# A change to a kernel

A Trainium2 kernel in raw Bass. Each change is traced through the code before it is run; then its result is given, and at the end why.

## The inputs

From the reference program:

~~~python
D_MODEL = 2048
BATCH = 1
SEQ = 256
DEPTH = 2
PLE_DIM = 256
N_EVEN = (DEPTH + 1) // 2
N_ODD = DEPTH // 2
CHUNK = 64
CONV_W = 4
EPS = 1e-6
A_DK = 128
A_WIDTH = D_MODEL // 2
A_HEADS = A_WIDTH // A_DK
A_DV = A_WIDTH // A_HEADS
A_QK = A_HEADS * A_DK
B_WIDTH = D_MODEL // 2
B_BLOCK = 128
B_BLOCKS = B_WIDTH // B_BLOCK
LRU_C = 8.0
C_DK = 128
C_DV = 256
C_WIDTH = D_MODEL
C_HEADS = C_WIDTH // C_DV
C_QK = C_HEADS * C_DK
EVEN_IN = 2 * A_QK + 2 * A_WIDTH + 2 * B_WIDTH
EVEN_MIX = A_WIDTH + B_WIDTH
ODD_IN = 2 * C_QK + 3 * C_WIDTH + 2 * C_HEADS
ODD_MIX = C_WIDTH
N_EVEN_2 = (DEPTH + 1) // 2
N_ODD_2 = DEPTH // 2
N_MEM = 256
ROPE_THETA = 500000.0
ROT_FRAC = 4
Q_BLOCK = 128
MLA_HEADS = 8
MLA_Q_RANK = 512
MLA_KV_RANK = 256
MLA_NOPE = 128
MLA_ROPE = 64
MLA_V = 128
MOBA_HEADS = 8
MOBA_DH = 128
MOBA_BLOCK = 256
MOBA_TOPK = 3
MOBA_QCHUNK = 32
SWA_HEADS = 16
SWA_KV_HEADS = 2
SWA_DH = 64
SWA_WINDOW = 128
DIL_HEADS = 6
DIL_DH = 128
MEM_HEADS = 4
MEM_DH = 128
def setup_inputs(seed=0):
    out = dict(first_inputs(seed))
    for name, value in second_inputs(seed + 1).items():
        if name != "x":
            out[name + "_2"] = value
    return out
def setup_inputs(seed=0):
    import zlib
    import numpy as np
    out = dict(_drawn_inputs(seed))
    spreads = {}
    factors = {'e_norm': 4.604,
     'a_lb_logits': 8.0,
     'a_norm': 7.356,
     'b_conv_b': 3.951,
     'b_b_r': 8.0,
     'b_b_i': 8.0,
     'o_norm': 5.548,
     'c_conv_b': 8.0,
     'c_b_i': 8.0,
     'c_norm': 8.0,
     'ple_norm': 4.487,
     'ev_norm_g_2': 8.0,
     'ev_q_norm_g_2': 8.0,
     'ev_kv_norm_g_2': 8.0,
     'ev_mem_norm_g_2': 8.0,
     'od_norm_g_2': 8.0,
     'od_sinks_2': 48.776,
     'od_mem_norm_g_2': 8.0,
     'final_norm_g_2': 7.852}
    for name, (base, spread) in spreads.items():
        noise = np.random.default_rng([zlib.crc32(name.encode()), seed]).standard_normal(out[name].shape)
        drawn = base * np.exp(spread * noise) if base else spread * noise
        out[name] = __import__('jax').numpy.asarray(drawn.astype(out[name].dtype))
    for name, factor in factors.items():
        out[name] = (out[name] * factor).astype(out[name].dtype)
    return out
~~~

## The kernel

This version passes the check below. Parts that the changes do not touch are left out, as marked.

~~~python
import numpy as np
T = 256
P = 128
D = 2048
KD = D // P
EPS = 1e-6
SLOTS = 4
RAW_SLOTS = 8
CELLS_MAX = 4
PACKED = P // 2
NEG = -1.0e30
def stage_table():
# ... lines 13 to 52 left out
def unit_cells(blocks, nb):
    n = 2 if blocks < 16 else 8 if blocks == 16 else 10
    small, more = divmod(blocks, n)
# ... lines 56 to 77 left out
        self.name, self.x, self.blocks, self.pairs, self.nb = row[:5]
# ... lines 79 to 131 left out
def build(nc, A, out):
# ... lines 133 to 138 left out
    ADD, SUB, MUL, MAX = ALU.add, ALU.subtract, ALU.mult, ALU.max
# ... lines 140 to 142 left out
    with ctx:
        def sb(name, shape, dt=F32):
            return ctx.enter_context(nc.sbuf_tensor(name, shape, dt))
        def sem(name):
            return ctx.enter_context(nc.semaphore(name))
        with nc.sbuf_tensor("oa", [P, 32, T], F32) as oa:
            pass
        xa = sb("xa", [P, 16, 2 * T], F32R)
        with nc.sbuf_tensor("ob", [P, 40, T], F32) as ob:
            pass
        xb = sb("xb", [P, 20, 2 * T], F32R)
        with nc.sbuf_tensor("os", [P, 12, T], F32) as os:
# ... lines 155 to 162 left out
        tb = sb("tb", [P, 2, T])
# ... lines 164 to 172 left out
        small = sb("small", [P, 64])
# ... lines 174 to 181 left out
        ps = ctx.enter_context(nc.psum_tensor("ps", [P, 8, 512], F32))
# ... lines 183 to 187 left out
        def spare(bank):
            return ps[:, bank, :].rearrange("p (a b) -> p a b", b=T)
        sq_next, sq_second = spare(4), spare(5)
        def level_sums(g):
            return ob[:, 8:14, :].rearrange("p a b -> p (a b)") if g == 0 else (
# ... lines 193 to 199 left out
        def wide(ap, n):
            return ap.unsqueeze(2).to_broadcast([P, n, T])
        def along(ap, n):
            return ap.unsqueeze(1).to_broadcast([P, n, T])
        x_loaded = [sem(f"x_loaded{i}") for i in range(8)]
        gain_loaded, ident_loaded = sem("gain_loaded"), sem("ident_loaded")
        cols_loaded, consts_loaded = sem("cols_loaded"), sem("consts_loaded")
        unit_loaded = [sem(f"unit_loaded{i}") for i in range(RAW_SLOTS)]
        act_rounded, unit_used = sem("act_rounded"), sem("unit_used")
        lo_pool, lo_dve = sem("lo_pool"), sem("lo_dve")
        pair_out = sem("pair_out")
        x_ready = sem("x_ready")
        sq_ready, sq_added, sums_ready = sem("sq_ready"), sem("sq_added"), sem("sums_ready")
        sq_folded = sem("sq_folded")
        var_ready, std_ready = sem("var_ready"), sem("std_ready")
        rs_ready, turned_ready, rst_ready = sem("rs_ready"), sem("turned_ready"), sem("rst_ready")
        dve_step, act_step = sem("dve_step"), sem("act_step")
        ones_set = sem("ones_set")
        stream_loaded = [sem("stream_loaded0"), sem("stream_loaded1")]
# ... lines 219 to 227 stand in the diff
        lr_conv, lr_w, lr_pre, lr_act, lr_x = (
            sem("lr_conv"), sem("lr_w"), sem("lr_pre"), sem("lr_act"), sem("lr_x"))
        lr_th, lr_a, lr_sq, lr_fix, lr_root, lr_u = (
            sem("lr_th"), sem("lr_a"), sem("lr_sq"), sem("lr_fix"), sem("lr_root"), sem("lr_u"))
        y_gate, y_done = sem("y_gate"), sem("y_done")
        g_sig = sem("g_sig")
        gained, new_h, hi_ready, gate_sum, gate_sig, h_gained = (
            sem("gained"), sem("new_h"), sem("hi_ready"), sem("gate_sum"), sem("gate_sig"), sem("h_gained"))
        cv_pre, cv_sig, cv_done = sem("cv_pre"), sem("cv_sig"), sem("cv_done")
        mg_split = sem("mg_split")
        mg_in, mg_exp, mg_lf, mg_g, mg_gcols, mg_max = (
            sem("mg_in"), sem("mg_exp"), sem("mg_lf"), sem("mg_g"), sem("mg_gcols"), sem("mg_max"))
        ml_s, ml_mask, ml_e, ml_p, ml_o, ml_h, ml_sums, ml_var, ml_std = (
            sem("ml_s"), sem("ml_mask"), sem("ml_e"), sem("ml_p"), sem("ml_o"), sem("ml_h"),
            sem("ml_sums"), sem("ml_var"), sem("ml_std"))
        ml_sq, ml_sq_sum, ml_den = sem("ml_sq"), sem("ml_sq_sum"), sem("ml_den")
        rope_loaded, kpe_ready = sem("rope_loaded"), sem("kpe_ready")
        at_s, at_neg, at_e, at_p, at_turned, at_pt, at_o, at_done = (
            sem("at_s"), sem("at_neg"), sem("at_e"), sem("at_p"), sem("at_turned"), sem("at_pt"), sem("at_o"),
            sem("at_done"))
# ... lines 248 to 254 left out
        for name, squares, additions in (("x", 8, 7), ("ple0", 8, 7), ("h1", 8, 7), ("mem", 8, 7), ("ple1", 8, 7),
                                         ("first", 16, 14), ("cq", 2, 1), ("ckv", 1, 0), ("x3", 8, 7), ("last", 8, 6)):
# ... lines 257 to 261 left out
        ZX_AT, ZX_END, n = {}, {}, 0
        for slot in range(18):
# ... lines 264 to 278 left out
        class Steps:
            def __init__(self, eng, s):
                self.eng, self.s, self.n = eng, s, 0
            def post(self, ins):
                self.n = self.n + 1
                ins.then_inc(self.s, 1)
            def wait(self):
                self.eng.wait_ge(self.s, self.n)
            def __call__(self, ins):
                self.post(ins)
                self.wait()
        loop_first = [0]
        def pairs_loop(eng, count, body, first=0, steps=None, per=0, turn=2):
# ... lines 292 to 331 left out
        def wait_lo(eng, st, p, q, back=0):
# ... lines 333 to 338 left out
            last = st.pairs - 1
# ... lines 340 to 343 left out
            eng.wait_ge(lo_dve if mine else lo_pool, (p + before) * each + (count - last * each))
        block = ctx.enter_context(nc.Block())
        @block.sync
        def _(sp):
            def load(st):
                wd = A["w_" + st.name]
                def pair(p, par, units=None):
                    for q in units or range(st.upp):
                        at = sum(st.sizes[:q])
                        slot, _, n, unit, _ = unit_of(st, p, par, q)
# ... lines 354 to 358 left out
                        sp.dma_start(raw[:, slot, 0:n], src[:, at:at + n]).then_inc(unit_loaded[slot], 16)
# ... lines 360 to 391 left out
        def _(pool):
            def split(st):
                def pair(p, par, units=None):
                    for q in units or range(st.upp):
                        if (not isinstance(p, int) or p >= st.lo_from) and q in st.lo_dve:
                            continue
                        at, slot, n, unit, _ = unit_of(st, p, par, q)
# ... lines 399 to 420 left out
                def sigmoid_zb(c):
                    zb = ob[:, 32 + 2 * c:34 + 2 * c, :]
                    pool.wait_ge(z_sig, 2 + c // 2)
                    nc.gpsimd.tensor_tensor(zb, zb, ob[:, 28 + 2 * c:30 + 2 * c, :] if c < 2 else
                                            ob[:, 12 + 2 * c:14 + 2 * c, :], MUL).then_inc(z_pool, 1)
# ... lines 426 to 438 left out
        def _(pe):
            mm = nc.tensor.matmul
            def product(st, p, par, new=None, units=None):
# ... lines 442 to 457 left out
                for q in units:
                    cells, slot = st.cells(p, q), unit_of(st, p, par, q)[1]
# ... lines 460 to 508 left out
            def sums(name):
                acc, half = square_sums(name)
# ... lines 511 to 513 left out
                mm(ps[:, 7, half * T:half * T + T], ones[:, :], acc[:, 0, :], start=True, stop=True).then_inc(sums_ready, 1)
# ... lines 515 to 530 left out
            def lru_gates(n):
# ... lines 532 to 538 left out
                for j in range(2):
                    wt = (gs, pt)[j][:, :, :, :].rearrange("p a b c -> p (a b c)")
                    ins = mm(ps[:, 4 + n % 4, j * T:(j + 1) * T], wt[:, n * P:(n + 1) * P], ob[:, n, :],
# ... lines 542 to 555 left out
            def head_sums(c):
                pe.wait_ge(hn_gate, c + 1)
                if c >= 2:
                    pe.wait_ge(hn_mix, c + 1)
                for j in range(2):
                    ins = mm(ps[:, HN_BANK[c], j * T:(j + 1) * T], ones[:, :], w[:, 8 + 2 * c + j, :],
                             start=True, stop=True)
                ins.then_inc(hn_sums, 1)
            for g in range(2):
                for level in range(9):
                    n = 9 * g + level
# ... lines 567 to 577 stand in the diff
                        if level < 8:
                            for tt in range(2):
                                c, size, half = hd * T + tt * P, 2 ** level, P // 2
                                bank, at = 4 + c // 512, c % 512
                                if level == 0:
                                    ins = mm(ps[:, bank, at:at + P], k_[:, hd, tt * P:(tt + 1) * P],
                                             q_[:, hd, tt * P:(tt + 1) * P], start=True, stop=True)
                                elif level == 7:
                                    ins = mm(ps[0:half, bank, at + half:at + P], k_[:, hd, tt * P:tt * P + half],
                                             q_[:, hd, tt * P + half:(tt + 1) * P], start=True, stop=True)
                                else:
                                    for side in range(2):
                                        here = slice(side * half, (side + 1) * half)
                                        to = ps[here, bank, at + side * half:at + (side + 1) * half]
                                        queries = q_[:, hd, tt * P + side * half:tt * P + (side + 1) * half]
                                        to, queries = (ap.rearrange("p (n s) -> p n s", s=size)[:, :, size // 2:size]
                                                       for ap in (to, queries))
                                        ins = mm(to, k_[:, hd, tt * P + side * half:tt * P + (side + 1) * half], queries,
                                                 start=True, stop=True)
                                        if (hd, tt, side) == (3, 1, 0):
                                            ins.then_inc(hg_lv_out, 1)
                        else:
                            ins = mm(ps[:, 4, hd * P:(hd + 1) * P], k_[:, hd, 0:P], q_[:, hd, P:T],
                                     start=True, stop=True)
                    ins.then_inc(hg_lv_out, 1 if 1 <= level <= 6 else 2)
                    if n == 17:
                        head_sums(0)
                    for k, (p, q) in enumerate(ZX_AT[n]):
                        product(zx, p, p % 2, units=(q,))
                        if n == 17 and k == 0:
                            pe.wait_ge(hg_masked, 18)
                            head_sums(1)
                pe.wait_ge(hg_masked, 9 * g + 9)
# ... lines 611 to 662 left out
            def ml_scores(hd):
# ... lines 664 to 668 left out
                mm(ps[:, 5, :], rows_of[:, hd:hd + 1].to_broadcast([P, P]), gm_parts, start=True, stop=True).then_inc(ml_s, 1)
# ... lines 670 to 738 left out
            def attend(couples, gate, a, values_ready, memory_ready=None):
                def chunk(c):
                    p, first, last = gate_chunk(couples, c)
# ... lines 742 to 744 left out
                for c, heads in enumerate(couples):
# ... lines 746 to 748 left out
                    else:
                        p, _, last = gate_chunk(couples, c)
# ... lines 751 to 784 left out
            for b in range(2):
                pe.wait_ge(sq_ready, NORMS["last"][2] + b)
# ... lines 787 to 789 left out
        def _(act):
# ... lines 791 to 800 left out
            def rounded(st, p, q, par=None):
                at, slot, n, unit, loads = unit_of(st, p, par, q)
# ... lines 803 to 805 left out
                if st.packed:
                    af(packed_halves(slot)[0], raw[:, at, 0:n].rearrange("p (c n) -> p c n", n=PACKED),
                       ACT.Copy).then_inc(act_rounded, 1)
                    return
                af(w_hi[:, slot, 0:n], raw[:, at, 0:n], ACT.Copy).then_inc(act_rounded, 1)
# ... lines 811 to 849 left out
            def round_h(name, update, j, par, gain):
# ... lines 851 to 858 left out
                if gain is None:
                    af(x[:, ds(j * 2, 2), 0:T], hp, ACT.Copy).then_inc(hi_ready, 1)
                else:
                    for b in range(2):
                        ins = af(x[:, ds(j * 2 + b, 1), 0:T], hp[:, b:b + 1, :], ACT.Copy,
                                 scale=cols[:, ds(j * 2 + (COL_AT[gain] + b), 1)])
# ... lines 865 to 867 left out
            def gain_stream(name, j, par, src, gain):
                if not (isinstance(j, int) and j < 2):
                    act.wait_ge(x_ready, j + (XR[name] - 1))
                for b in range(2):
                    ins = af(spare(5 - par)[:, b, :], src[:, b, :], ACT.Copy,
                             scale=cols[:, ds(j * 2 + (COL_AT[gain] + b), 1)])
# ... lines 874 to 885 left out
            def x_norm(k):
                j = k - 7
                if 0 <= j < 8:
                    if j > 2:
                        act.wait_ge(sq_added, j - 2)
                    af(spare(6 + j % 2) if j else sq_sum, h[:, 2 * j:2 * j + 2, :], ACT.Square).then_inc(sq_ready, 1)
# ... lines 892 to 899 left out
            def lru_sigmoids(n):
# ... lines 901 to 904 left out
                af(ob[:, 8 + n, :], pre[:, 0:T], ACT.Sigmoid, bias=col("b_b_r", 1, n)).then_inc(lr_act, 1)
                af(pre[:, T:2 * T], pre[:, T:2 * T], ACT.Sigmoid, bias=col("b_b_i", 1, n)).then_inc(lr_act, 1)
            def ein_behind(p, par, q):
                if (p, q) == (2, 2):
                    root("x", RS_LAYER)
                if (p, q) == (3, 1):
                    act.wait_ge(par_in, 1)
                    af(small[:, 0:24], small[:, 0:24], ACT.Exp).then_inc(par_exp, 1)
# ... lines 913 to 915 left out
                if p == 9:
                    r = ob[:, 8 + q, :]
# ... lines 918 to 921 left out
                    af(ps[:, 4 + q // 2, q % 2 * T:(q % 2 + 1) * T], r, ACT.Tanh,
                       scale=small[:, 40 + q:41 + q]).then_inc(lr_th, 1)
                    act.wait_ge(lr_th, q + 1)
                    af(r, r, ACT.Exp, scale=small[:, 48 + q:49 + q]).then_inc(lr_a, 1)
                if p == 10:
                    c = q % 4
                    if q < 4:
                        act.wait_ge(lr_a, 2 * c + 2)
                        af(ob[:, 24 + 2 * c:26 + 2 * c, :], ob[:, 8 + 2 * c:10 + 2 * c, :], ACT.Square).then_inc(lr_sq, 1)
                    else:
                        act.wait_ge(lr_fix, c + 1)
                        af(ps[:, 4 + c, :], ps[:, 4 + c, :], ACT.Sqrt).then_inc(lr_root, 1)
                if p == 11 and q < 4:
                    act.wait_ge(lr_u, q + 1)
                    act.wait_ge(pair_out, STORED["ein"] + 8)
# ... lines 937 to 946 stand in the diff
                    act.wait_ge(pair_out, STORED["ein"] + 9 + c)
# ... lines 948 to 963 stand in the diff
                act.wait_ge(hg_o, g + 1)
                for k in range(2):
                    af(w[:, 8 + 4 * g + 2 * k:10 + 4 * g + 2 * k, :], spare(6 + k), ACT.Square).then_inc(hn_gate, 1)
            def y_high(src, c, k):
                af(xb[:, 2 * k:2 * k + 2, 0:T], src, ACT.Copy).then_inc(y_hi, 1)
            def head_roots(c):
                r = w[:, 8 + 2 * c:10 + 2 * c, :]
                act.wait_ge(hn_sums, c + 1)
                step(af(r, spare(HN_BANK[c]), ACT.Abs_reciprocal_sqrt, bias=small[:, 56:57], scale=1.0 / P))
                af(roots_squared(c), r, ACT.Square).then_inc(hn_std, 1)
            def keep_ple0(p):
                st = ST["ple0"]
                act.wait_ge(unit_used, st.unit0 + (p + 1) * st.upp)
                act.wait_ge(pair_out, st.pair0 + p)
                af(ob[:, 2 * p + 24:2 * p + 26, :], one_bank(st, p), ACT.Copy).then_inc(pair_out, 1)
            def ple_unit(p):
                rounded(ple0, p, 0)
            for slot in range(18):
# ... lines 982 to 989 stand in the diff
                        act.wait_ge(z_dve, 1)
                        af(ob[:, 16:20, :], ob[:, 36:40, :], ACT.Sigmoid).then_inc(z_sig, 1)
                        y_high(w[:, 32:34, :], 0, 0)
# ... lines 993 to 999 stand in the diff
                        y_high(w[:, 34:36, :], 1, 1)
                if slot == 4:
                    act.wait_ge(pair_out, STORED["einz"] + 2)
                    af(ob[:, 16:20, :], w[:, 24:28, :], ACT.Sigmoid).then_inc(z_sig, 1)
                if slot == 10:
                    act.wait_ge(pair_out, STORED["einz"] + 4)
                    af(ob[:, 28:32, :], ob[:, 32:36, :], ACT.Sigmoid).then_inc(z_sig, 1)
            act.wait_ge(pair_out, STORED["einz"] + 7)
            act.wait_ge(z_pool, 3)
            af(ob[:, 28:30, :], w[:, 28:30, :], ACT.Sigmoid).then_inc(z_sig, 1)
# ... lines 1010 to 1017 left out
            af(ob[:, 30:32, :], w[:, 30:32, :], ACT.Sigmoid).then_inc(z_sig, 1)
# ... lines 1019 to 1023 left out
            y_high(spare(HN_BANK[0]), 0, 4)
# ... lines 1025 to 1050 left out
            def keep_ple(p):
# ... lines 1052 to 1055 left out
                af(pl_of(1, p), one_bank(st, p), ACT.Copy).then_inc(pair_out, 1)
# ... lines 1057 to 1095 left out
            def gate_sigmoid(sg, p, par):
                act.wait_ge(gate_sum, p + (GS[sg.name] + 1))
                a = ps[:, banks(sg, par), 0:T]
                af(a, a, ACT.Sigmoid).then_inc(gate_sig, 1)
# ... lines 1100 to 1112 left out
            def conv_sigmoid(p, par):
# ... lines 1114 to 1116 left out
                af(sm[:, par, :, :], spare(4 + par), ACT.Sigmoid).then_inc(cv_sig, 1)
            def mg_behind(p, par, q):
                if p == 0 and q == 4:
                    conv_sigmoid(7, 1)
                if p == 0 and q == 10:
                    act.wait_ge(mg_in, 1)
                    af(w[:, 36, :], w[:, 36, :], ACT.Exp, scale=-1.0).then_inc(mg_exp, 1)
# ... lines 1124 to 1135 left out
                if p == 1 and q == 13:
                    act.wait_ge(mg_g, 2)
                    af(small[:, 0:16], ps[:, 7, 0:16], ACT.Copy).then_inc(mg_gcols, 1)
# ... lines 1139 to 1147 left out
            def head_gates(hd):
# ... lines 1149 to 1152 left out
                af(w[:, 36:38, :], oa[:, 4 * hd:4 * hd + 2, :], ACT.Sigmoid).then_inc(y_gate, 1)
# ... lines 1154 to 1156 left out
            for hd in range(8):
                gates_chunk(3 * hd)
                act.wait_ge(ml_mask, hd + 1)
                for kt in range(2):
                    af(sm[:, 0, kt, kt * P:T], sm[:, 0, kt, kt * P:T], ACT.Exp, scale=-1.0,
                       bias=small[:, 8 * kt + hd:8 * kt + hd + 1]).then_inc(ml_e, 1)
# ... lines 1163 to 1254 left out
            def attend(couples, gate, a, then):
                st = ST[gate]
                def chunk(c, start, end):
                    p, first, last = gate_chunk(couples, c)
# ... lines 1259 to 1268 left out
                for c, heads in enumerate(couples):
                    p, _, last = gate_chunk(couples, c)
# ... lines 1271 to 1324 left out
            def gain_last(j):
                act.wait_ge(sq_ready, j + (NORMS["last"][0] + 1))
                for b in range(2):
                    ins = af(h[:, ds(j * 2 + b, 1), :], h[:, ds(j * 2 + b, 1), :], ACT.Copy,
                             scale=cols[:, ds(j * 2 + (COL_AT["final_norm_2"] + b), 1)])
# ... lines 1330 to 1355 left out
        def _(dve):
            step = Steps(dve, dve_step)
            tt, ts, stt, cp = (nc.vector.tensor_tensor, nc.vector.tensor_scalar, nc.vector.scalar_tensor_tensor,
# ... lines 1359 to 1367 left out
            def lower(st, p, par):
# ... lines 1369 to 1371 left out
                for q in st.lo_dve:
                    at, slot, n, unit, _ = unit_of(st, p, par, q)
# ... lines 1374 to 1387 left out
            def take(st, p, par, dst, scale):
                tt(dst, sums_of(st, p, par), along(rs[:, scale, :], st.nb), MUL).then_inc(pair_out, 1)
# ... lines 1390 to 1403 left out
            def root(name, which, width):
                half = square_sums(name)[1]
                dve.wait_ge(sums_ready, ROOTS[name] + (2 if name in ("first", "cq") else 1))
                ts(ps[:, 6, 0:T], ps[:, 7, half * T:half * T + T], 1.0 / width, EPS, MUL, ADD).then_inc(var_ready, 1)
# ... lines 1408 to 1421 left out
            def lower_x(src, x, kt, count, gain=None):
                hi, lo = (x[:, ds(kt, 2), half * T:(half + 1) * T] for half in range(2))
                if gain is None:
                    tt(lo, src, hi.bitcast(F32), SUB).then_inc(x_ready, 1)
# ... lines 1426 to 1470 left out
            for j in range(1, 8):
                dve.wait_ge(sq_ready, j + 1)
                tt(sq_sum, sq_sum, spare(6 + j % 2), ADD).then_inc(sq_added, 1)
# ... lines 1474 to 1477 left out
            tt(w[:, 32:34, :], a, tb[:, :, :], ADD).then_inc(pair_out, 1)
# ... lines 1479 to 1484 left out
            def bounds_in():
# ... lines 1486 to 1489 left out
                ts(small[:, 16:24], small[:, 40:48], -1.0, None, MUL).then_inc(par_in, 1)
            def bounds_out():
# ... lines 1492 to 1500 left out
                ts(small[:, 48:56], small[:, 40:48], -1.0, None, MUL).then_inc(par_done, 1)
                step(tt(col("ev_norm"), col("ev_norm"), col("final_norm"), MUL))
            def convolve_block(n):
                xb_, xc = w[:, 32 + n, :], ob[:, n, :]
# ... lines 1505 to 1511 left out
                step.post(stt(xc[:, 3:T], xb_[:, 0:T - 3], tap(0), acc[:, 3:T], MUL, ADD))
                cp(xc[:, 0:3], acc[:, 0:3]).then_inc(lr_conv, 1)
            def turned_scale(n, at, count=2):
                dve.wait_ge(turned_ready, n)
                cp(rst[:, at:at + count], ps[:, 7, T:T + count]).then_inc(rst_ready, 1)
                dve.wait_ge(rst_ready, n)
            def values(name, p, scale, *runs):
# ... lines 1519 to 1521 left out
                for t in range(2):
                    at = 0
                    for k, (block, n) in enumerate(runs):
                        ins = ts(w[:, block:block + n, t * P:(t + 1) * P],
                                 ps[:, 2 * par + t, at * P:(at + n) * P].rearrange("p (a b) -> p a b", b=P),
                                 rst[:, scale + t:scale + t + 1], None, MUL)
                        at += n
                        if t == 0 or k < len(runs) - 1:
                            step.post(ins)
# ... lines 1531 to 1541 stand in the diff
                    take(ST["ein"], p, p % 2, w[:, at:at + 2, :], RS_LAYER)
                    dve.wait_ge(pair_out, STORED["ein"] + p + 1)
                if p == 1:
                    dve.wait_ge(pair_out, STORED["ein"] + 1)
                    step(tt(w[:, 32:34, :], w[:, 32:34, :], along(rs[:, RS_LAYER, :], 2), MUL))
                if p == 1:
                    bounds_in()
                if p == 2:
# ... lines 1550 to 1558 left out
                if p in (5, 7):
                    for n in range(2 * p - 10, 2 * p - 6):
                        dve.wait_ge(lr_act, 2 * n + 2)
                        tt(ig[:, n, :], ps[:, 4 + n % 4, T:2 * T], ob[:, n, :], MUL).then_inc(lr_x, 1)
                if p == 8:
                    dve.wait_ge(consts_loaded, 16 * 4)
                    step(cp(lvl[:, :, :].rearrange("p a b -> p (a b)"), ob[:, 36:40, :].rearrange("p a b -> p (a b)")))
                    dve.wait_ge(lr_x, 8)
                if p == 9:
                    for c in range(4):
                        dve.wait_ge(lr_th, 2 * c + 2)
                        dve.wait_ge(lr_sq, c + 1)
                        stt(spare(4 + c), ob[:, 24 + 2 * c:26 + 2 * c, :], 1.0, spare(4 + c), ADD, MUL).then_inc(lr_fix, 1)
                    for c in range(4):
                        dve.wait_ge(lr_root, c + 1)
                        u = ig[:, 2 * c:2 * c + 2, :]
                        tt(u, u, spare(4 + c), MUL).then_inc(lr_u, 1)
                if p == 10:
                    dve.wait_ge(lr_u, 4)
                    for c in range(4):
                        dve.wait_ge(hg_sig, c + 1)
                        qc = q[:, 2 * c:2 * c + 2, :]
                        tt(qc, qc, spare(4 + c), MUL).then_inc(hg_q, 1)
                    for n in range(4):
                        recur(n)
            for n in range(4, 6):
                recur(n)
            for c in range(4):
                dve.wait_ge(hg_sig, 5 + c)
# ... lines 1588 to 1638 stand in the diff
                if level < 8:
                    size = max(2 ** level, 1)
                    later = slice(size // 2, size)
                    nc.vector.copy_predicated(
                        am[:, 0:1024].rearrange("p (c n s) -> p c n s", c=8, s=size)[:, :, :, later],
                        lvl[:, level, :].rearrange("p (n s) -> p n s", s=size)[:, :, later].unsqueeze(1).to_broadcast(
                            [P, 8, P // size, size - size // 2]),
                        ps[:, 4:6, :].rearrange("p a b -> p (a b)").rearrange(
                            "p (c n s) -> p c n s", c=8, s=size)[:, :, :, later],
                    ).then_inc(hg_masked, 1)
                else:
                    cp(am[:, 1024:1536], ps[:, 4, :]).then_inc(hg_masked, 1)
                dve.wait_ge(hg_masked, n + 1)
            def gated_by(c):
                y = w[:, 32 + 2 * c:34 + 2 * c, :]
                dve.wait_ge(z_pool, 3 + c)
                tt(y, y, ob[:, 32 + 2 * c:34 + 2 * c, :], MUL).then_inc(z_dve, 1)
                dve.wait_ge(z_dve, c + 1)
            def results(slot):
                p = ZX_END.get(slot - 1)
                if p is not None:
                    buf, at = (w, 24) if p < 2 else (ob, 28) if p < 6 else (w, 16)
                    store("einz", buf, at, RS_LAYER, p, p + 1)
            def mixed(g, k):
                dve.wait_ge(hn_gate, 2 * g + k + 1)
                for j in range(2):
                    hd = 4 * g + 2 * k + j
                    ins = stt(w[:, hd, :], spare(6 + k)[:, j, :], col("a_norm", 1, hd), w[:, 24 + hd, :], MUL, MUL)
                    if j == 0:
                        step.post(ins)
                ins.then_inc(hn_mix, 1)
            def head_out(c):
                v, r, yc = spare(HN_BANK[c]), w[:, 8 + 2 * c:10 + 2 * c, :], w[:, 2 * c:2 * c + 2, :]
# ... lines 1672 to 1674 left out
                dve.wait_ge(hn_mix, c + 1)
                stt(v, v, -0.5 / P, yc, MUL, MUL).then_inc(hn_y, 1)
                dve.wait_ge(hn_y, c + 1)
            def y_low(src, k):
                dve.wait_ge(y_hi, k + 1)
                lower_x(src, xb, 2 * k, XR["y0"] + k + 1)
            def keep_ple(p):
                st = ST["ple0"]
                dve.wait_ge(unit_used, st.unit0 + (p + 1) * st.upp)
                cp(w[:, 2 * p + 16:2 * p + 18, :], one_bank(st, p)).then_inc(pair_out, 1)
            step(nc.vector.memset(small[:, 56:57], EPS))
# ... lines 1686 to 1714 stand in the diff
                    if g and level in (4, 6):
                        gated_by(level // 2 - 2)
                    masked(g, level)
                    if g and level == 5:
                        y_low(w[:, 32:34, :], 0)
                    if g and level == 8:
                        y_low(w[:, 34:36, :], 1)
                    if level != 7:
# ... lines 1723 to 1730 left out
            step(tt(z, z, ob[:, 30:32, :], MUL))
# ... lines 1732 to 1738 left out
            y_low(spare(HN_BANK[0]), 4)
            head_out(2)
            y_low(spare(HN_BANK[1]), 5)
# ... lines 1742 to 1744 left out
            def tail(l, x_h, x_next, gain_next, x_next_buf):
# ... lines 1746 to 1762 left out
                def gate_pair(p, par, pl=w, pl_at=16):
# ... lines 1764 to 1766 left out
                    tt(a, a, tb[:, :, :], ADD).then_inc(gate_sum, 1)
# ... lines 1768 to 1772 left out
                    step.wait()
# ... lines 1774 to 1788 left out
                late = (lambda p, par: gate_pair(p, par, ob, 24)) if l == 0 else gate_pair
# ... lines 1790 to 1804 left out
            def silu(p, par):
                dve.wait_ge(cv_sig, p + 1)
                tt(w[:, ds(p * 2, 2), :], spare(4 + par), sm[:, par, :, :], MUL).then_inc(cv_done, 1)
# ... lines 1808 to 1841 left out
            for p in range(4):
# ... lines 1843 to 1849 left out
                if p == 0:
                    dve.wait_ge(mg_g, 1)
                    step(nc.vector.tensor_tensor_scan(gm, t2, ps[:, 6, 0:T], 0.0, MUL, MAX))
                    tt(t0, gm, ps[:, 6, T:2 * T], SUB).then_inc(mg_max, 1)
# ... lines 1854 to 1856 left out
            cp(gm_parts, gms).then_inc(mg_split, 1)
            dve.wait_ge(mg_split, 2)
            tt(gm_parts[ROW_LOW:ROW_LOW + 32, :], gms[0:32, :], gm_parts[0:32, :].bitcast(F32), SUB).then_inc(mg_split, 1)
# ... lines 1860 to 1959 left out
            for k, at in ((0, 28), (1, 43)):
                half = slice(k * P // 2, (k + 1) * P // 2)
# ... lines 1962 to 2057 left out
            def attend(couples, gate, a, x_at, x_count):
# ... lines 2059 to 2062 left out
                for c, heads in enumerate(couples):
                    p, _, last = gate_chunk(couples, c)
                    gated, with_sink = last == st.upp, heads[0]["sink"] is not None
                    more = c + 1 < len(couples)
                    if gated:
                        gate = sums_of(st, p, p % 2)
# ... lines 2069 to 2166 left out
def _head(qk, v, o, mask, scale, gate=None, sink=None):
# ... lines 2168 to 2171 left out
MLA_COUPLES = _couples([
    _head([(i, 12 + i, 0, 128), (8 + i // 2, (28, 43)[i % 2], 0, 128)], (20 + i, 0, 128, 0), i, 1, 192.0 ** -0.5,
          gate=(i - 1, i) if i % 2 else None) for i in range(8)])
MOBA_COUPLES = _couples([
    _head([(i, 8 + i, 0, 128)], (16 + i, 0, 128, 0), i, 1, 128.0 ** -0.5,
          gate=(i - 1, i) if i % 2 else None) for i in range(8)] + [
    _head([(24 + i, 35 + i, 0, 128)], (39 + i, 0, 128, 0), 24 + i, None, 128.0 ** -0.5,
          gate=(24 + i - 1, 24 + i) if i % 2 else None) for i in range(4)])
OD_COUPLES = _couples([
    _head([(j, 8, 64 * g, 64)], (9, 64 * g, 64, 64 * g), j, 2, 64.0 ** -0.5, sink=j + 8 * g,
          gate=(j - 1, j) if j % 2 and g else None) for j in range(8) for g in range(2)] + [
    _head([(10 + i, 16 + i, 0, 128)], (22 + i, 0, 128, 0), 10 + i, 3, 128.0 ** -0.5,
          gate=(10 + i - 1, 10 + i) if i % 2 else None) for i in range(6)] + [
    _head([(28 + i, 32 + i, 0, 128)], (36 + i, 0, 128, 0), 28 + i, None, 128.0 ** -0.5,
          gate=(28 + i - 1, 28 + i) if i % 2 else None) for i in range(4)])
# ... lines 2187 to 2198 left out
def constants():
# ... lines 2200 to 2221 left out
    for level in range(1, 8):
        size = 2 ** level
# ... lines 2224 to 2229 left out
        for at in range(0, P, width):
# ... lines 2231 to 2335 left out
~~~

## The check

Each version is built for the chip and then run in the instruction-level simulator with its race detector on. The run must end, and the outputs must be finite and agree with the reference within bounds. A version can fail by a data race, a semaphore race, a deadlock, NaN or inf, wrong values, a read of memory that it has not written, or a refusal by the build. The simulator fills memory that was never written with NaN and refuses most reads of bytes that still belong to an earlier tile. The race detector takes semaphore waits and drains, with what follows from them, as order. Queue order serves between TensorE's matmuls and transposes, except in the row-tile case below; on another engine it does not order a compute instruction's write after an earlier compute instruction's read, whatever the distance. It also counts as data races, when nothing orders them, two engines on one PSUM bank and 32-partition quadrant, reads included; two matmuls from different row tiles of one tiling mode into one bank and quadrant; and two Pool instructions in which different Q7 cores both read or both write the same 16 partitions, the cores being counted from each operand's start partition. A wait on an engine's compute instruction covers its earlier compute instructions. Most reads of SBUF or PSUM bytes last written under another tensor's name are refused, padding included.

## Change 1, to the kernel above

~~~diff
--- before.py
+++ after.py
@@ -219,9 +219,9 @@
         out_stored = sem("out_stored")
         h_ready = sem("h_ready")
         par_in, par_exp, par_done = sem("par_in"), sem("par_exp"), sem("par_done")
-        hg_sig, hg_q, hg_logf, hg_qk = sem("hg_sig"), sem("hg_q"), sem("hg_logf"), sem("hg_qk")
-        hg_diff, hg_exp, hg_lv_in, hg_lv_out, hg_masked = (
-            sem("hg_diff"), sem("hg_exp"), sem("hg_lv_in"), sem("hg_lv_out"), sem("hg_masked"))
+        hg_sig, hg_q, hg_forget, hg_qk = sem("hg_sig"), sem("hg_q"), sem("hg_forget"), sem("hg_qk")
+        hg_decay, hg_lv_in, hg_lv_out, hg_masked = (
+            sem("hg_decay"), sem("hg_lv_in"), sem("hg_lv_out"), sem("hg_masked"))
         hg_o, hn_mix = sem("hg_o"), sem("hn_mix")
         hn_sums, hn_std, hn_gate = sem("hn_sums"), sem("hn_std"), sem("hn_gate")
         z_sig, z_pool, z_dve, y_hi, hn_y = sem("z_sig"), sem("z_pool"), sem("z_dve"), sem("y_hi"), sem("hn_y")
@@ -567,11 +567,11 @@
                     if level == 0:
                         pe.wait_ge(hg_q, 4)
                         pe.wait_ge(hg_qk, 4)
-                        pe.wait_ge(hg_logf, 8)
+                        pe.wait_ge(hg_forget, 8)
                         q_, k_ = w[:, 4 * g:4 * g + 4, :], ob[:, 4 * g:4 * g + 4, :]
                     else:
                         pe.wait_ge(hg_lv_in, 8 * g + level)
-                        q_, k_ = ob[:, 20:24, :], ob[:, 24:28, :]
+                        q_ = ob[:, 20:24, :]
                     if n:
                         pe.wait_ge(hg_masked, n)
                     for hd in range(4):
@@ -937,10 +937,9 @@
                     af(spare(4 + q), w[:, 2 * q:2 * q + 2, :], ACT.Sigmoid).then_inc(hg_sig, 1)
             stage("ein", first=2, peel=10, behind=ein_behind)
             stream("p0", 0, 0)
-            grown = ps[:, 6:8, :].rearrange("p a b -> p (a b)")
-            def decay(g, level):
-                act.wait_ge(hg_diff, 8 * g + level)
-                af(grown, grown, ACT.Exp).then_inc(hg_exp, 1)
+            def decays_in():
+                act.wait_ge(hn_mix, 2)
+                af(ps[:, 6:8, :].rearrange("p a (b c) -> p (a b) c", c=T), w[:, 12:16, :], ACT.Copy).then_inc(hg_decay, 1)
             def hgrn_inputs(p, par, q):
                 if p == 0 and 1 <= q <= 4:
                     c = q - 1
@@ -948,16 +947,16 @@
                     act.wait_ge(hg_q, c + 1)
                     af(spare(4 + c), w[:, 8 + 2 * c:10 + 2 * c, :], ACT.Sigmoid, scale=-1.0).then_inc(hg_sig, 1)
                 if p == 0 and 6 <= q <= 9:
-                    c = q - 6
-                    act.wait_ge(hg_qk, c + 1)
-                    af(spare(4 + c), w[:, 8 + 2 * c:10 + 2 * c, :], ACT.Sigmoid).then_inc(hg_sig, 1)
-                hd = 16 * p + q - 10
-                if 0 <= hd < 8:
-                    act.wait_ge(hg_sig, 9 + hd // 2)
-                    af(w[:, 8 + hd, :], spare(4 + hd // 2)[:, hd % 2, :], ACT.Ln, bias=small[:, 24 + hd:25 + hd],
-                       scale=small[:, 32 + hd:33 + hd]).then_inc(hg_logf, 1)
-                if (p, q) == (1, 6):
-                    decay(0, 1)
+                    c = (q - 4) % 4
+                    act.wait_ge(hg_qk, q - 5)
+                    af(spare(4 + (c + 2) % 4), w[:, 8 + 2 * c:10 + 2 * c, :], ACT.Sigmoid).then_inc(hg_sig, 1)
+                i = 16 * p + q - 10
+                if 0 <= i < 8:
+                    hd = (i + 4) % 8
+                    act.wait_ge(hg_sig, 9 + i // 2)
+                    gate = spare(4 + i // 2)[:, hd % 2, :]
+                    af(w[:, 8 + hd, :] if hd >= 4 else gate, gate, ACT.Identity, bias=small[:, 24 + hd:25 + hd],
+                       scale=small[:, 32 + hd:33 + hd]).then_inc(hg_forget, 1)
             stage("einv", peel=2, behind=hgrn_inputs)
             zx, ple0 = ST["einz"], ST["ple0"]
             def head_squares(g):
@@ -982,8 +981,6 @@
                 g, level = divmod(slot, 9)
                 for k, (p, q) in enumerate(ZX_AT[slot]):
                     rounded(zx, p, q)
-                    if k == len(ZX_AT[slot]) - 1 and 1 <= level < 8:
-                        decay(g, level + 1)
                     if slot == 14 and k == 1:
                         act.wait_ge(pair_out, STORED["einz"] + 6)
                         act.wait_ge(z_pool, 2)
@@ -993,7 +990,7 @@
                     if slot == 9 and k == 2:
                         head_squares(0)
                     if slot == 9 and k == 3:
-                        decay(1, 1)
+                        decays_in()
                     if slot == 17 and k == 0:
                         act.wait_ge(hg_lv_in, 16)
                         act.wait_ge(z_dve, 2)
@@ -1531,11 +1528,7 @@
                 ins.then_inc(pair_out, 1)
             def recur(n):
                 step.post(nc.vector.tensor_tensor_scan(y_lru[:, n, :], r_[:, n, :], ig[:, n, :], 0.0, MUL, ADD))
-            def log_sums(hd):
-                dve.wait_ge(hg_logf, hd + 1)
-                b_ = w[:, 8 + hd, :]
-                step.post(nc.vector.tensor_tensor_scan(b_, kept, b_, 0.0, MUL, ADD))
-            q, kk, kept = w[:, 0:8, :], ob[:, 0:8, :], tb[:, 0, :]
+            q, kk = w[:, 0:8, :], ob[:, 0:8, :]
             for p in range(12):
                 at = 32 + 2 * p if p < 4 else 2 * p - 8
                 if p:
@@ -1588,51 +1581,31 @@
                 tt(kk[:, 2 * c:2 * c + 2, :], spare(4 + c), wide(oml[:, 2 * c:2 * c + 2], 2), MUL).then_inc(hg_qk, 1)
             for n in range(6, 8):
                 recur(n)
-            step(nc.vector.memset(kept, 1.0))
-            for c in range(1, 4):
-                step.post(nc.vector.memset(kept[:, 64 * c:64 * c + 1], 0.0))
-            step.wait()
-            for hd in range(4):
-                log_sums(hd)
-            grown = ps[:, 6:8, :].rearrange("p a b -> p (a b)")
-            def differences(g, level):
-                b = w[:, 8 + 4 * g:12 + 4 * g, :].rearrange("p a b -> p (a b)")
-                size = 2 ** level
-                half = size // 2
-                ev = grown.rearrange("p (n s) -> p n s", s=size)
-                bv = b.rearrange("p (n s) -> p n s", s=size)
-                n = 1024 // size
-                if level <= 6:
-                    mid = bv[:, :, half - 1:half].to_broadcast([P, n, half])
-                    step.post(tt(ev[:, :, half:size], bv[:, :, half:size], mid, SUB))
-                    ins = tt(ev[:, :, 0:half], mid, bv[:, :, 0:half], SUB)
-                elif level == 7:
-                    step.post(cp(ev[:, :, 64:128], bv[:, :, 64:128]))
-                    ins = tt(ev[:, :, 0:64], bv[:, :, 63:64].to_broadcast([P, n, 64]), bv[:, :, 0:64], SUB)
-                else:
-                    def last(c):
-                        return bv[:, :, 64 * c + 63:64 * c + 64].to_broadcast([P, n, 64])
-                    step.post(cp(ev[:, :, 128:192], bv[:, :, 128:192]))
-                    step.post(tt(ev[:, :, 192:256], bv[:, :, 192:256], last(2), ADD))
-                    step.post(tt(ev[:, :, 64:128], last(1), bv[:, :, 64:128], SUB))
-                    step(tt(ev[:, :, 0:64], last(0), bv[:, :, 0:64], SUB))
-                    ins = tt(ev[:, :, 0:64], ev[:, :, 0:64], last(1), ADD)
-                ins.then_inc(hg_diff, 1)
-            def scaled(g, level):
-                qg, kg = w[:, 4 * g:4 * g + 4, :], ob[:, 4 * g:4 * g + 4, :]
-                dve.wait_ge(hg_exp, 8 * g + level)
-                if level > 1:
-                    dve.wait_ge(hg_lv_out, 2 * (9 * g + level))
-                elif g:
+            decays = ps[:, 6:8, :].rearrange("p a b -> p (a b)")
+            def first_queries(g):
+                if g:
                     dve.wait_ge(hg_lv_out, 18)
-                size = 2 ** level
-                def halves(ap):
-                    return ap.rearrange("p a b -> p (a b)").rearrange("p (n s) -> p n s", s=size)
-                lh, rh_, e = slice(0, size // 2), slice(size // 2, size), ps[:, 6:8, :]
-                step.post(tt(halves(ob[:, 20:24, :])[:, :, rh_], halves(qg)[:, :, rh_], halves(e)[:, :, rh_], MUL))
-                tt(halves(ob[:, 24:28, :])[:, :, lh], halves(kg)[:, :, lh], halves(e)[:, :, lh],
-                   MUL).then_inc(hg_lv_in, 1)
+                f = w[:, 12:16, :] if g else ps[:, 6:8, :].rearrange("p a (b c) -> p (a b) c", c=T)
+                tt(ob[:, 20:24, :], w[:, 4 * g:4 * g + 4, :], f, MUL).then_inc(hg_lv_in, 1)
+                dve.wait_ge(hg_lv_in, 8 * g + 1)
+            def carried(g, level):
+                half = 2 ** (level - 2)
+                def blocks(ap):
+                    return ap.rearrange("p (n s) -> p n s", s=2 * half)
+                def flat(ap):
+                    return blocks(ap.rearrange("p a b -> p (a b)"))
+                qb, kb, f = flat(ob[:, 20:24, :]), flat(ob[:, 4 * g:4 * g + 4, :]), blocks(decays)
+                dve.wait_ge(hg_lv_out, 2 * (9 * g + level))
+                if g and level == 2:
+                    dve.wait_ge(hg_decay, 1)
+                early, late = f[:, :, 0:1], f[:, :, half:half + 1]
+                shape = [P, 512 // half, half]
+                step.post(tt(qb[:, :, half:2 * half], qb[:, :, half:2 * half], early.to_broadcast(shape), MUL))
+                tt(kb[:, :, 0:half], kb[:, :, 0:half], late.to_broadcast(shape), MUL).then_inc(hg_lv_in, 1)
+                if level < 8:
+                    step.post(tt(early, early, late, MUL))
                 dve.wait_ge(hg_lv_in, 8 * g + level)
+                step.wait()
             def masked(g, level):
                 n, am = 9 * g + level, level_sums(g)
                 dve.wait_ge(hg_lv_out, 2 * (n + 1))
@@ -1686,29 +1659,25 @@
             step(nc.vector.memset(level_sums(0)[:, 0:1024], 0.0))
             dve.wait_ge(hg_q, 4)
             dve.wait_ge(hg_qk, 4)
-            dve.wait_ge(hg_logf, 8)
-            differences(0, 1)
+            dve.wait_ge(hg_forget, 8)
+            first_queries(0)
             streamed("p0", 0, 0, None, xs, 0)
             values("einv", 0, RST_X, (16, 4))
-            for hd in range(4, 8):
-                log_sums(hd)
-            step.wait()
             values("einv", 1, RST_X, (20, 4))
             for g in range(2):
                 if g:
                     step(nc.vector.memset(level_sums(1)[:, 0:1024], 0.0))
+                    first_queries(1)
                     dve.wait_ge(hg_o, 1)
                     dve.wait_ge(z_pool, 2)
                     for k in range(2):
                         mixed(0, k)
                     dve.wait_ge(hn_mix, 2)
-                    differences(1, 1)
                 masked(g, 0)
                 for level in range(1, 9):
-                    scaled(g, level)
-                    if level < 8:
-                        differences(g, level + 1)
-                    else:
+                    if level > 1:
+                        carried(g, level)
+                    if level == 8:
                         results(9 * g + 7)
                     if level == 1:
                         results(9 * g)
~~~

### Trace

1. Hunks in order.
- Semaphores: `hg_logf` becomes `hg_forget`, `hg_diff`/`hg_exp` go, `hg_decay` arrives.
- PE: level 0 waits on `hg_forget`. Levels 1 to 8 take `q_` from ob[20:24] and keep `k_` = ob[4g:4g+4].
- ACT: `decay` is replaced by `decays_in` (w[12:16] copied to banks 6-7).
- ACT `hgrn_inputs`: the sigmoid order is rotated, and Ln becomes Identity into w[12:16] or in place in banks 6-7.
- ACT slots: the per-level `decay` calls go, and slot 9 calls `decays_in`.
- DVE: `log_sums`, `kept`, `differences` and `scaled` go; `first_queries` and `carried` arrive (ob[20:24], ob[4g:4g+4], banks 6-7).
- DVE driver: the call order changes accordingly.

2. Sigmoid rotation. q=6,7,8,9 gives c=2,3,0,1, targets spare(4),(5),(6),(7), and waits `hg_qk` 1,2,3,4. The DVE product for c=0 read spare(4) and posts `hg_qk` 1, and so on for the rest, so each bank is free when rewritten. `hg_sig` reaches 9 to 12. For i=0..3, hd=4..7 reads spare(4),(5) and writes w[12..15]. For i=4..7, hd=0..3 works in place in spare(6),(7). The wait `9 + i // 2` names the right sigmoid, which also was the last reader of those w rows. Banks and heads agree.

3. Arithmetic. Level 1 needs q1·f1 against raw k0, which `first_queries` gives. Level 2: half=1, so q1 gains f0, k0 gains f1, and f0 becomes f0·f1. Level 3: half=2, so q[2:4] gains the product kept at 0, and k[0:2] gains that kept at 2. Level 8: half=64, 8 blocks of 128, shape [P, 8, 64], matching 1024 columns. Queries hold products from the start of each 128 and keys hold products to its end, as `k_[:, hd, 0:P]` against `q_[:, hd, P:T]` wants. Values are right if the order holds.

4. Does removing `step(nc.vector.memset(kept, 1.0))` expose the scans `recur(4..7)` to the memset of ob[8:12] or to the write of ob[20:24]? `recur` posts on `dve_step`, and `step(nc.vector.memset(small[:, 56:57], EPS))` waits for the whole count before either write. That closes it.

5. PE reads against DVE's in-place keys. `carried(g, level)` first waits `hg_lv_out` ≥ 2(9g+level). Each level adds two: 1+1 for levels 1 to 6, 2 otherwise. `carried(0,2)` waits for 4, which is levels 0 and 1 done; `carried(1,8)` waits for 34, which is levels up to 7 of g=1. PE has finished with the old keys and queries. `hg_lv_in` runs 1..8 and 9..16, matching PE's waits.

6. Inside `carried`, is the in-place product ordered after the query product? The order on DVE is:
`step.post(tt(qb[:, :, half:2 * half], qb[...], early.to_broadcast(shape), MUL))`
`tt(kb[...], ..., late...).then_inc(hg_lv_in, 1)`
`step.post(tt(early, early, late, MUL))`
At g=0, level=2, the first reads columns 0, 2, 4, ... of banks 6-7, and the third writes those same columns. Between them stands one tt and no wait. `dve.wait_ge(hg_lv_in, ...)` and `step.wait()` come only after the third. `Steps.post` only increments. Under the stated check, DVE queue order does not order a write after an earlier read at any distance. The Trainium skill's VectorE page describes a DRAIN between ops, but warns that it is not a data-visibility fence, and the detector counts only waits and explicit drains. This is an unordered write after read in PSUM, reached on every path, first in `carried(0, 2)` and again through level 7 of both groups. The removed code did not have this shape: `scaled` ended in `dve.wait_ge(hg_lv_in, 8 * g + level)` before `differences` rewrote the banks.

7. `first_queries(0)` in front of `carried`: it reads banks 6-7 and writes ob[20:24], then waits on `hg_lv_in` 1. Its operands come after `hg_forget` 8. At g=1 it waits `hg_lv_out` 18, so PE has left ob[20:24]. It takes one PSUM input at most, so the operand is legal. This closes.

8. `decays_in`: ACT waits `hn_mix` 2. DVE's two `mixed(0, k)` calls wait on `hn_gate`, so ACT's own squares of spare(6),(7) are covered. DVE reaches `mixed` after `hg_o` 1 and `z_pool` 2, neither depending on `decays_in`, and the squares are issued at k==2 before the wait at k==3, so no cycle appears. `carried(1, 2)` waits `hg_decay` 1. The source w[12:16] is not touched by `head_squares(0)`, which writes w[8:12]. PE's o product into banks 6-7 follows `hg_masked` 9g+9, after the last read in `carried(g, 8)`. This closes.

9. `k_` now lives in ob[4:8] while PE works on g=1. Does anything write there early? The layout opens `ob` as [P, 40, T], closes it, then opens `xb` as [P, 20, 2T]: the same 40 KiB per partition, evidently the same bytes. `y_high(w[34:36], 1, 1)` writes `xb[:, 2:4, 0:T]`, which is then ob rows 4 and 6. ACT issues it at slot 17, k==0, after `act.wait_ge(hg_lv_in, 16)` and `z_dve` 2. Formerly `hg_lv_in` 16 meant DVE had finished reading ob[4:8] in `scaled(1, 8)`, and PE read a copy in ob[24:28]. Now the same count is what releases PE's level-8 matmuls, `k_[:, hd, 0:P]` with hd 0 and 2 in rows 4 and 6. ACT and PE are both let go by one increment, and no printed wait on `hg_lv_out` 36 stands before the ACT write. `rounded` before it has hidden waits, but for k==0 its product on PE comes after the level's matmuls, so it cannot wait for its own unit. This is a second data race, cross-engine, at slot 17.

10. `y_low(w[34:36], 1)` writes the other rows, 5 and 7, after `masked(1, 8)`, which waits `hg_lv_out` 36. That one is ordered. `y_high` k=0 at slot 14 hits rows 0 and 2, keys of g=0, unused by then. Both close.

11. Weighing. The arithmetic, counts and semaphore chains hold. Two unordered pairs remain: DVE's overwrite of `early` after its own broadcast read, met first at level 2 of the first group and certain on every schedule, and ACT's `xb` write against PE's level-8 key reads, much later. If ACT ran first there, PE's read would be just as unordered with the write, but the earlier race comes before. The forecast is a data race.

Verdict before the run: it fails with a data race (chance of passing: 4 in 100).

### Result

The version was refused by the build.

~~~text
AssertionError: tensor_tensor: in0 and in1 cannot both be in PSUM; an instruction reads at most one non-scalar input from PSUM (copy one to SBUF first)
  line 2301, in kernel: build(nc, A, out)
  line 1352, in build: @block.vector
  line 1679, in _: carried(g, level)
  line 1606, in carried: step.post(tt(early, early, late, MUL))
~~~

## Trying a fix

The build refuses `step.post(tt(early, early, late, MUL))` in `carried`: both inputs are in PSUM. `decays` is `ps[:, 6:8, :]`, and `early` and `late` are columns 0 and `half` of each of its blocks. The change added this line; the other new products pair PSUM with `w` or `ob`. A repair that keeps this `tensor_tensor` must put one input in SBUF. `ob[:, 24:28, :]`, the old key copy, has no printed use in these levels; level 2 needs 512 columns, which is two rows. A `step` on the copy also orders the query product's read of `early` before the overwrite, the race of step 6. Step 9's race needs ACT to wait for `hg_lv_out` 36 before `y_high`, since `hg_lv_in` 16 only releases PE's level 8 key reads.

~~~diff
--- before.py
+++ after.py
@@ -993,5 +993,5 @@
                         decays_in()
                     if slot == 17 and k == 0:
-                        act.wait_ge(hg_lv_in, 16)
+                        act.wait_ge(hg_lv_out, 36)
                         act.wait_ge(z_dve, 2)
                         y_high(w[:, 34:36, :], 1, 1)
@@ -1604,5 +1604,7 @@
                 tt(kb[:, :, 0:half], kb[:, :, 0:half], late.to_broadcast(shape), MUL).then_inc(hg_lv_in, 1)
                 if level < 8:
-                    step.post(tt(early, early, late, MUL))
+                    held = ob[:, 24:26, :].rearrange("p a b -> p (a b)")[:, 0:512 // half].unsqueeze(2)
+                    step(cp(held, late))
+                    step.post(tt(early, early, held, MUL))
                 dve.wait_ge(hg_lv_in, 8 * g + level)
                 step.wait()
~~~

The multiplication now reads one PSUM and one SBUF operand. The wait on the copy covers both broadcast products, and the closing `step.wait()` frees `held` for the next level. PE reaches `hg_lv_out` 36 from `hg_lv_in` 16 and `hg_masked` 17, neither of which needs ACT's slot 17 work, so no cycle appears. The remaining risks are a left-out user of `ob[:, 24:26, :]` and a hazard elsewhere that the build refusal hid. The traced arithmetic holds, so passing is more likely. Chance of passing: 82 in 100.

The patched version passed the check.

The run confirms that the build accepts the fold and that the patched version passes; it was not run on a chip. The patch cures the refusal with one more copy per fold. Neither the `step` on that copy nor the wait on `hg_lv_out` 36 was tested alone, so neither race is proven by a run. "the other new products pair PSUM with `w` or `ob`" is false for `first_queries(1)`: it multiplies two `w` slices, both in SBUF.

## Why change 1 failed

A VectorE instruction may take at most one non-scalar input from PSUM; the message states it, and so does the Trainium skill's PSUM page. The removed code kept to it: `differences` took the log sums from `w`, and where level 8 read `ev` back from PSUM, its other input was `last(1)` in `w`. `scaled` paired `w` or `ob` with one PSUM operand. Keeping the running products in banks 6 and 7 and folding them there removed that split.

On a chip. The build refuses this version, so no program exists and nothing reaches a chip.

The trace in hindsight. Step 6 quoted `step.post(tt(early, early, late, MUL))` and even called the banks PSUM, but tested only its ordering. Operand legality was assumed. Step 7 applied the one-PSUM-input limit to `first_queries` and did not carry it back to `carried`. The definition `decays = ps[:, 6:8, :]...` with `early, late = f[:, :, 0:1], f[:, :, half:half + 1]` showed both inputs before any run. A build refusal precedes any race, so step 11 ranked wrongly.

The write after read that step 6 found is a sound reading of the printed lines, but no run showed it. In the patched version the fold follows `step(cp(held, late))`, whose wait orders it after the read of `early`. Step 9's race of `y_high(w[:, 34:36, :], 1, 1)` with the level-8 key reads was not shown by a run either. The patched version waits on `hg_lv_out` 36 instead of `hg_lv_in` 16, so it does not have it.

To carry over. When a change adds a VectorE instruction with two tensor inputs, or moves an input of one to another memory, trace each tensor input back to its memory and count the PSUM ones before looking at ordering. At most one may be in PSUM.
